# A change to a kernel

A Trainium2 kernel in raw Bass. Each change is traced through the code before it is run; then its result is given, and at the end why.

## The inputs

From the reference program:

~~~python
D_MODEL = 1024
BATCH = 1
SEQ = 256
DEPTH = 1
CHUNK = 64
Q_BLOCK = 128
POOL_WINDOWS = (2, 4, 8, 16)
N_POOL_GROUPS = len(POOL_WINDOWS)
POOL_WIDTH = D_MODEL // 2
POOL_GROUP = POOL_WIDTH // N_POOL_GROUPS
N_HEADS = 4
HEAD_DIM = D_MODEL // 16
V_HEAD_DIM = 2 * HEAD_DIM
QK_WIDTH = N_HEADS * 2 * HEAD_DIM
ATTN_WIDTH = N_HEADS * V_HEAD_DIM
ROT_DIM = HEAD_DIM // 4
ROPE_THETA = 500000.0
N_BRANCHES = 2
IN_WIDTH = POOL_WIDTH + 2 * QK_WIDTH + ATTN_WIDTH + N_BRANCHES * D_MODEL
N_EXPERTS = 32
TOP_K = 4
D_EXPERT = D_MODEL
SWIGLU_LIMIT = 7.0
SWIGLU_ALPHA = 1.702
NORM_EPS = 1e-6
kernel_name = "hybrid_pool_diffattn_moe_block"
_drawn_inputs = setup_inputs
def setup_inputs(seed: int = 0) -> dict:
    key = jax.random.key(seed)
    ks = jax.random.split(key, 26)
    f32 = jnp.float32
    nrm = lambda k, shape, sc: jax.random.normal(k, shape, f32) * sc
    L, D, E, F = DEPTH, D_MODEL, N_EXPERTS, D_EXPERT
    return {
        "x": nrm(ks[0], (BATCH, SEQ, D), 1.0),
        "mix_norm_g": 1.0 + nrm(ks[1], (L, D), 0.05),
        "w_in": nrm(ks[2], (L, D, IN_WIDTH), D ** -0.5),
        "b_branch_gate": nrm(ks[3], (L, N_BRANCHES * D), 0.02),
        "pool_w": nrm(ks[4], (L, N_POOL_GROUPS, POOL_GROUP, POOL_GROUP), POOL_GROUP ** -0.5),
        "pool_scale": 1.0 + nrm(ks[5], (L, POOL_WIDTH), 0.1),
        "pool_up": nrm(ks[6], (L, POOL_WIDTH, D), POOL_WIDTH ** -0.5),
        "q_norm_g": 1.0 + nrm(ks[7], (L, HEAD_DIM), 0.05),
        "k_norm_g": 1.0 + nrm(ks[8], (L, HEAD_DIM), 0.05),
        "lambda_q1": nrm(ks[9], (L, HEAD_DIM), 0.1),
        "lambda_k1": nrm(ks[10], (L, HEAD_DIM), 0.1),
        "lambda_q2": nrm(ks[11], (L, HEAD_DIM), 0.1),
        "lambda_k2": nrm(ks[12], (L, HEAD_DIM), 0.1),
        "subln_g": 1.0 + nrm(ks[13], (L, V_HEAD_DIM), 0.05),
        "attn_up": nrm(ks[14], (L, ATTN_WIDTH, D), ATTN_WIDTH ** -0.5),
        "w_out": nrm(ks[15], (L, D, D), D ** -0.5),
        "ffn_norm_g": 1.0 + nrm(ks[16], (L, D), 0.05),
        "router_w": nrm(ks[17], (L, D, E), D ** -0.5),
        "router_b": nrm(ks[18], (L, E), 0.01),
        "exp_w_gate": nrm(ks[19], (L, E, D, F), D ** -0.5),
        "exp_b_gate": nrm(ks[20], (L, E, F), 0.02),
        "exp_w_up": nrm(ks[21], (L, E, D, F), D ** -0.5),
        "exp_b_up": nrm(ks[22], (L, E, F), 0.02),
        "exp_w_down": nrm(ks[23], (L, E, F, D), F ** -0.5),
        "exp_b_down": nrm(ks[24], (L, E, D), 0.02),
    }
def setup_inputs(seed=0):
    import zlib
    import numpy as np
    out = dict(_drawn_inputs(seed))
    spreads = {}
    factors = {'b_branch_gate': 3.16,
     'lambda_k1': 5.419,
     'exp_b_gate': 7.054,
     'exp_b_up': 8.0,
     'exp_b_down': 6.691}
    for name, (base, spread) in spreads.items():
        noise = np.random.default_rng([zlib.crc32(name.encode()), seed]).standard_normal(out[name].shape)
        drawn = base * np.exp(spread * noise) if base else spread * noise
        out[name] = __import__('jax').numpy.asarray(drawn.astype(out[name].dtype))
    for name, factor in factors.items():
        out[name] = (out[name] * factor).astype(out[name].dtype)
    return out
~~~

## The kernel

This version passes the check below. Parts that the changes do not touch are left out, as marked.

~~~python
from contextlib import ExitStack
import numpy as np
import concourse.bass as bass
from concourse import mybir
ALU = mybir.AluOpType
ACT = mybir.ActivationFunctionType
AX = mybir.AxisListType
F32 = mybir.dt.float32
F32R = mybir.dt.float32r
BF16 = mybir.dt.bfloat16
I32 = mybir.dt.int32
P = 128
D = 1024
S = 256
NT = S // P
NC = D // P
# ... lines 17 to 23 left out
E = 32
# ... lines 25 to 31 left out
HALF = 512
# ... lines 33 to 37 left out
UNROLL = 5
STEPS = E // UNROLL - 1
PIECES_PER_EXPERT = 6
MATRICES = 3
HOLDS = 5
HOLD = 2 * PIECE
# ... lines 44 to 61 left out
def build(nc, A, consts, out):
    with ExitStack() as ctx:
        def sb(name, shape, dt=F32):
            return ctx.enter_context(nc.sbuf_tensor(name, shape, dt))
        def sem(name):
            return ctx.enter_context(nc.semaphore(name))
# ... lines 68 to 82 left out
        def part(n):
            at = taken[0]
            taken[0] += n
            assert taken[0] <= ARENA, taken[0]
            return arena[:, at:at + n]
        def rounded(at, n):
            return arena_r[:, at:at + n]
        places = {}
        hold_front = part(HOLD)
# ... lines 92 to 122 left out
        xt = part(NT * D).rearrange("p (t d) -> p t d", t=NT)
# ... lines 124 to 136 left out
        early_place = gate[:, 0:NC, :].rearrange("p c s -> p (c s)")
# ... lines 138 to 171 left out
        y_out = arena[:, places["x"]:places["x"] + NT * D].rearrange("p (t d) -> p t d", t=NT)
# ... lines 173 to 218 left out
        matrix_in = [sem(f"matrix_in{k}") for k in range(HOLDS)]
        lower_in = [sem(f"lower_in{k}") for k in range(HOLDS)]
# ... lines 221 to 228 left out
        piece_done = sem("piece_done")
# ... lines 230 to 234 left out
        mix_in = sem("mix_in")
        q_in = [sem(f"q_in{q}") for q in range(3)]
        mix_ready = sem("mix_ready")
        diag_ready = sem("diag_ready")
        filler_ready = sem("filler_ready")
        spread = sem("spread")
        normed_T = sem("normed_T")
        gain_in = sem("gain_in")
        par_in = sem("par_in")
        out_done = sem("out_done")
        dve_step = sem("dve_step")
        pool_step = sem("pool_step")
        cols_T = sem("cols_T")
        cols_ready = sem("cols_ready")
        x_sq = sem("x_sq")
        x_var = sem("x_var")
        x_std = sem("x_std")
        h_T = sem("h_T")
        hT_ready = sem("hT_ready")
        h_hi = sem("h_hi")
        h_lo = sem("h_lo")
        w_hi = sem("w_hi")
        w_lo = sem("w_lo")
        y_hi = sem("y_hi")
        strip_done = sem("strip_done")
        strip_free = [sem("strip_free0"), sem("strip_free1")]
        qk_var = sem("qk_var")
        qk_std = sem("qk_std")
        qk_ready = sem("qk_ready")
        qk_T = sem("qk_T")
        q_moved = sem("q_moved")
        k_moved = sem("k_moved")
        pooled = sem("pooled")
        scored = sem("scored")
        max_ready = sem("max_ready")
        exp_ready = sem("exp_ready")
        diff_ready = sem("diff_ready")
        diff_T = sem("diff_T")
        diffT_ready = sem("diffT_ready")
        o_done = sem("o_done")
        o_ready = sem("o_ready")
        o_var = sem("o_var")
        o_std = sem("o_std")
        o_normed = sem("o_normed")
        o_T = sem("o_T")
        o_hi = sem("o_hi")
        o_lo = sem("o_lo")
        merged = sem("merged")
        m_hi = sem("m_hi")
        m_lo = sem("m_lo")
        wo_done = sem("wo_done")
        x2_ready = sem("x2_ready")
        x2_sq = sem("x2_sq")
        x2_var = sem("x2_var")
        x2_std = sem("x2_std")
        x2_root = sem("x2_root")
        x2_T = sem("x2_T")
        logit_done = sem("logit_done")
        logit_first = sem("logit_first")
        top_ready = sem("top_ready")
        top_exp = sem("top_exp")
        rw_ready = sem("rw_ready")
        x2T_even = sem("x2T_even")
        x2T_odd = sem("x2T_odd")
        x2T_last = sem("x2T_last")
        part_done = sem("part_done")
        part_moved = sem("part_moved")
        counts_ready = sem("counts_ready")
        four_ready = sem("four_ready")
        mask_ready = sem("mask_ready")
        chosen_ready = sem("chosen_ready")
        rank_first = sem("rank_first")
        rank_done = sem("rank_done")
        rows_added = sem("rows_added")
        lam_exp = sem("lam_exp")
        lam_sum = sem("lam_sum")
        rounds_ready = sem("rounds_ready")
        comb_ready = sem("comb_ready")
        comb_T = sem("comb_T")
        weights_ready = sem("weights_ready")
        quarter_done = sem("quarter_done")
        quarter_in = [[sem(f"quarter_in{k}_{h}") for h in range(2)] for k in range(HOLDS)]
        last_quarter_in = sem("last_quarter_in")
        left_seats_in = sem("left_seats_in")
        right_cut_in = sem("right_cut_in")
        rows_down = sem("rows_down")
        pick_ready = sem("pick_ready")
        first_pick = sem("first_pick")
        gathered = sem("gathered")
        h_in_ready = sem("h_in_ready")
        g_ready = sem("g_ready")
        sig_ready = sem("sig_ready")
        act_ready = sem("act_ready")
        pick_T = sem("pick_T")
        pickT_ready = sem("pickT_ready")
        expert_step = sem("expert_step")
        hg_ready = sem("hg_ready")
        h_turned = sem("h_turned")
        act_T = sem("act_T")
        actT_ready = sem("actT_ready")
        y_ready = sem("y_ready")
        bias_in = sem("bias_in")
        bias_hi = sem("bias_hi")
        bias_ready = sem("bias_ready")
        scattered = sem("scattered")
        act_out_ready = sem("act_out_ready")
        dve_out_ready = sem("dve_out_ready")
        block = ctx.enter_context(nc.Block())
        w_in = A["w_in"][0].rearrange("(c p) n -> p c n", p=P)
        w_out = A["w_out"][0].rearrange("(c p) n -> p c n", p=P)
        def whole(w):
            return w.rearrange("(c p) n -> p c n", p=P)
        def cut(w, half):
            return w[:, :, HALF * half:HALF * (half + 1)]
        front = ([w_in[:, :, 512 + 512 * i:1024 + 512 * i] for i in range(3)] + [w_in[:, :, 0:512]]
                 + [w_in[:, :, 2048 + 512 * i:2560 + 512 * i] for i in range(2)]
                 + [whole(A["pool_up"][0])]
                 + [w_in[:, :, 3072 + 512 * i:3584 + 512 * i] for i in range(2)]
                 + [whole(A["attn_up"][0])] + [cut(w_out, 0), cut(w_out, 1)])
        Q_P, K_P, V_P, U_P, GA_P, PUP_P, GB_P, AUP_P, WO_P = 0, 1, 2, 3, 4, 6, 7, 9, 10
        FRONT = len(front)
        WO_ORDER = [(0, 0, 0), (1, 0, 0), (0, 1, 0), (1, 1, 0), (1, 1, 1)]
        QUARTER = HALF // 2
        def wo_count(t, half, part=0):
            return WO_ORDER.index((t, half, part)) + 1
        def wo_columns(t, half, part):
            return (HALF + QUARTER * part, QUARTER) if (t, half) == (1, 1) else (HALF * half, HALF)
        def wo_sum(t, half, part=0):
            bank = 4 if part else 4 + 2 * t + half
            return ps[:, bank, 0:wo_columns(t, half, part)[1]]
        HIS, H_SLOT = 3, 7
        SPLIT = [K_P, V_P, U_P, GA_P, GA_P + 1, PUP_P, GB_P, GB_P + 1, AUP_P, WO_P, WO_P + 1]
        def hi_slot(n):
            return LAND + SPLIT.index(n) % HIS
        GB1, WO1 = GB_P + 1, WO_P + 1
        ORDER = [GB1 % LAND, H_SLOT, AUP_P % LAND, hi_slot(AUP_P), WO_P % LAND, hi_slot(WO_P), WO1 % LAND, hi_slot(WO1)]
        LEFT_BY = [None, GB1, AUP_P, WO_P, WO1]
        assert sorted(ORDER) == list(range(SLOTS))
        seat = [ORDER.index(k) for k in range(SLOTS)]
        def as_chunks(ap, wide):
            return ap.rearrange("p (c n) -> p c n", c=4 if wide else NC)
        def front_slot(n, wide=False):
            return as_chunks(ring[:, seat[n % LAND], :], wide)
        def split_piece(n):
            return ring_r[seat[hi_slot(n)]][:], ring_r[seat[n % LAND]][:]
        def split_slot(n, wide=False):
            return tuple(as_chunks(ap, wide) for ap in split_piece(n))
        def by_columns(ap):
            return ap.rearrange("p (q c n) -> p c q n", q=2, c=NC)
        def hold(k):
            if k == 0:
                return hold_front.rearrange("p (h x) -> p h x", h=2)
            return ring[:, 2 * (k - 1):2 * k, :]
        def hold_chunks(k):
            return hold(k).rearrange("p h (c n) -> p h c n", c=4)
        def landings(k):
            return len([n for n in range(k, MATRICES * E, HOLDS) if n not in TAIL])
        PASS = MATRICES * UNROLL
        PAIR = MATRICES * (E - 2)
        FINE = E - 5
        GATE30, UP30, GATE31, DOWN30, UP31, DOWN31 = range(PAIR, PAIR + 6)
# ... lines 396 to 402 stand in the diff
            if n < PAIR:
                return divmod(n, MATRICES)
            return ((E - 2, 0), (E - 2, 1), (E - 1, 0), (E - 2, 2), (E - 1, 1), (E - 1, 2))[n - PAIR]
        h_split = tuple(ring_r[seat[H_SLOT]][:, NC * S * i:NC * S * (i + 1)].rearrange("p (c s) -> p c s", c=NC)
                        for i in range(2))
        PARTS = 4
        def lo_count(n, q):
            return PARTS * SPLIT.index(n) + q + 1
        def quarter(ap, q):
            return ap[:, PIECE // PARTS * q:PIECE // PARTS * (q + 1)]
        units = [(t, h) for t in range(NT) for h in range(HEADS)]
        STEPS_ATT = len(units) + 2
        strips = ([("qkv", i) for i in range(6)] + [("u", g) for g in range(NG)]
                  + [("gate", c) for c in range(NC - 1)] + [("group", i) for i in range(2)] + [("gate", NC - 1)]
                  + [("pup", c) for c in range(NC)] + [("gate", NC + c) for c in range(NC)]
                  + [("aup", c) for c in range(NC)])
        strip_no = {s: n for n, s in enumerate(strips)}
        def strip_bank(s):
            return ps[:, strip_no[s] % 2, :]
        def strip_wait(eng, s):
            eng.wait_ge(strip_done, strip_no[s] + 1)
        def strip_release(ins, s):
            ins.then_inc(strip_free[strip_no[s] % 2], 1)
        def strip_read(eng, s):
            eng.wait_ge(strip_free[strip_no[s] % 2], strip_no[s] // 2 + 1)
        def front_piece_free(eng, n):
            last = {Q_P: ("qkv", 1), K_P: ("qkv", 3), V_P: ("qkv", 5), U_P: ("u", 3), GA_P: ("gate", 3),
                    GA_P + 1: ("gate", 7), PUP_P: ("pup", NC - 1), GB_P: ("gate", 11), GB_P + 1: ("gate", 15),
                    AUP_P: ("aup", NC - 1)}
            if n in last:
                strip_wait(eng, last[n])
            else:
                eng.wait_ge(wo_done, wo_count(1, n - WO_P, n - WO_P))
        @block.sync
        def _(sp):
            def weights_of(n):
                return A[("exp_w_gate", "exp_w_up", "exp_w_down")[matrix(n)[1]]][0]
            def flat_rows(n, expert=None):
                src = weights_of(n).rearrange("e (p r) n -> p e (r n)", p=P)
                return src[:, bass.ds(matrix(n)[0] if expert is None else expert, 1), :].rearrange("p e x -> p (e x)")
            def by_halves(n, expert=None):
# ... lines 444 to 456 stand in the diff
                expert = base + in_pass
                if not halves:
                    sp.dma_start(hold(k).rearrange("p h x -> p (h x)"), flat_rows(n, expert)).then_inc(matrix_in[k], 16)
                    return
                src = by_halves(n, expert)
                if n in TAIL:
                    for signal, c0, c1 in zip(TAIL_IN[n], TAIL[n], TAIL[n][1:]):
                        if c0 == 4:
                            sp.wait_ge(piece_done, of_round + both_halves)
                        half, first = divmod(c0, 4)
                        columns = slice(D * first, D * (first + c1 - c0))
                        sp.dma_start(hold(k)[:, half, columns], src[:, half, columns]).then_inc(signal, 16)
                    return
                sp.dma_start(hold(k)[:, 0, :], src[:, 0, :]).then_inc(matrix_in[k], 16)
                sp.wait_ge(piece_done, of_round + both_halves)
                sp.dma_start(hold(k)[:, 1, :], src[:, 1, :]).then_inc(lower_in[k], 16)
            def load_first_holds():
                for n in range(1, HOLDS - 1):
                    front_piece_free(sp, LEFT_BY[n])
                    sp.dma_start(hold(n).rearrange("p h x -> p (h x)"), flat_rows(n)).then_inc(matrix_in[n], 16)
                last_seats = by_halves(HOLDS - 1)
                sp.wait_ge(wo_done, wo_count(1, 1, 0))
                sp.dma_start(hold(HOLDS - 1)[:, :, 0:2 * D], last_seats[:, :, 0:2 * D]).then_inc(left_seats_in, 16)
                sp.wait_ge(wo_done, wo_count(1, 1, 1))
                sp.dma_start(late_place, flat_rows(0)[:, 6 * D:]).then_inc(last_quarter_in, 16)
                sp.dma_start(hold(HOLDS - 1)[:, :, 2 * D:], last_seats[:, :, 2 * D:]).then_inc(matrix_in[HOLDS - 1], 16)
# ... lines 483 to 500 stand in the diff
                        load_matrix(r, step * UNROLL, n)
                for n in range(PASS * STEPS, MATRICES * E):
                    load_matrix(r, 0, n)
            sp.dma_start(xt[:, 0, :], A["x"][0, 0:P, :]).then_inc(x_in[0], 16)
            r0, src = rows[0]
            sp.dma_start(prow[r0:r0 + src.shape[0], :], src).then_inc(mix_in, 16)
            sp.dma_start(xt[:, 1, :], A["x"][0, P:S, :]).then_inc(x_in[1], 16)
            for q in range(3):
                sp.dma_start(front_slot(Q_P)[:, 2 * q:2 * q + 2, :], front[Q_P][:, 2 * q:2 * q + 2, :]).then_inc(q_in[q], 16)
            sp.dma_start(front_slot(Q_P)[:, 6:8, :], front[Q_P][:, 6:8, :]).then_inc(slot_in[Q_P % LAND], 16)
            for n, src in enumerate(front):
                if n == Q_P:
                    continue
                if n == V_P:
                    for dst, par in params:
                        sp.dma_start(dst, par).then_inc(par_in, 16)
                if n >= LAND:
                    front_piece_free(sp, n - LAND)
                if n == WO1:
                    land = by_columns(ring[:, seat[n % LAND], :])
                    sp.dma_start(land[:, :, 0, :], src[:, :, 0:QUARTER]).then_inc(slot_in[n % LAND], 16)
                    sp.dma_start(land[:, :, 1, :], src[:, :, QUARTER:]).then_inc(right_cut_in, 16)
                else:
                    sp.dma_start(front_slot(n, wide=src.shape[1] == 4), src).then_inc(slot_in[n % LAND], 16)
                if n == WO_P:
                    sp.wait_ge(o_T, NT)
                    whole_gate, halves_down = flat_rows(0), by_halves(HOLDS)
                    sp.dma_start(hold_front[:, 0:6 * D], whole_gate[:, 0:6 * D]).then_inc(matrix_in[0], 16)
                    sp.dma_start(hold(0)[:, 1, 2 * D:], halves_down[:, 1, 2 * D:]).then_inc(lower_in[0], 16)
                if n == GB_P + 1:
                    sp.wait_ge(qk_T, 4)
                    for row in range(4):
                        half = row // 2
                        rows_at = slice(E * row, E * (row + 1))
                        sp.dma_start(bias_raw[rows_at, 0, :], A["exp_b_gate"][0]).then_inc(bias_in, 16)
                        sp.dma_start(bias_raw[rows_at, 1, :], A["exp_b_up"][0]).then_inc(bias_in, 16)
                        sp.dma_start(down_raw[rows_at, :],
                                     A["exp_b_down"][0][:, HALF * half:HALF * (half + 1)]).then_inc(bias_in, 16)
                if n == WO_P + 1:
                    sp.wait_ge(bias_ready, 3)
                    for t in range(NT):
                        sp.dma_start(xt[:, t, :], A["x"][0, P * t:P * (t + 1), :]).then_inc(x_again, 16)
            load_first_holds()
            load_round(0)
            sp.wait_ge(rounds_ready, 1)
            rounds = sp.value_load(rounds_i[0:1, 0:1], min_val=1, max_val=ROUNDS)
            with sp.If(rounds > 1):
                with sp.Fori(1, rounds) as r:
                    for n in range(HOLDS):
                        load_matrix(r, 0, n)
                    load_round(r)
            for i, (t, half) in enumerate(((0, 0), (0, 1), (1, 1))):
                part_cols = slice(HALF * half, HALF * (half + 1))
                if half == 0:
                    sp.wait_ge(act_out_ready, t + 1)
                else:
                    sp.wait_ge(dve_out_ready, t + 1)
                sp.dma_start(out[0, P * t:P * (t + 1), part_cols], y_out[:, t, part_cols]).then_inc(out_done, 16)
            sp.wait_ge(out_done, 16 * 2 * NT)
        @block.tensor
        def _(pe):
            mm, tr = nc.tensor.matmul, nc.tensor.transpose
            ALL = slice(None)
            def piece_wait(n):
                pe.wait_ge(slot_in[n % LAND], 16 * (n // LAND + 1))
            def split_wait(n, q):
                pe.wait_ge(w_hi, PARTS * SPLIT.index(n) + q + 1)
                pe.wait_ge(w_lo, lo_count(n, q))
            def mm3(dst, a, b, start, stop):
                mm(dst, a[0], b[1], start=start, stop=False)
                mm(dst, a[1], b[0], start=False, stop=False)
                return mm(dst, a[0], b[0], start=False, stop=stop)
            def both(ops, *at):
                return tuple(ap[at] for ap in ops)
            def strip_start(s):
                n = strip_no[s]
                if n >= 2:
                    pe.wait_ge(strip_free[n % 2], n // 2)
            pe.wait_ge(filler_ready, 1)
            for _ in range(8):
# ... lines 581 to 604 left out
            for i, piece in enumerate((Q_P, K_P, V_P)):
                for t in range(NT):
# ... lines 607 to 611 left out
                    elif piece == K_P and t == 0:
# ... lines 613 to 706 left out
            def up(kind, piece, src):
                for m in range(NC):
                    strip_start((kind, m))
                    for k in range(4):
                        if m == 0:
                            split_wait(piece, k)
                        last = mm3(strip_bank((kind, m))[:, 0:S],
                                   both(split_slot(piece, wide=True), ALL, k, slice(P * m, P * (m + 1))),
                                   both(src, ALL, k), start=(k == 0), stop=(k == 3))
# ... lines 716 to 766 left out
                    last = tr(ps[:, 2 * t + q, P * c:P * (c + 1)],
                              xt[:, t, P * (4 * q + c):P * (4 * q + c + 1)], ident)
                last.then_inc(x2_T, 1)
            def turn_quarter(part):
                pe.wait_ge(x2_ready, wo_count(1, 1, part))
                if part:
                    pe.wait_ge(x2T_last, 1)
                for c in range(2 * part, 2 * part + 2):
                    last = tr(ps[:, 3, P * c:P * (c + 1)], xt[:, 1, P * (4 + c):P * (5 + c)], ident)
                last.then_inc(x2_T, 1)
            def logit_bank(t):
                return ps[:, 5 + 2 * t, 0:E]
            def fold_parts(t):
                if t == 0:
                    pe.wait_ge(part_moved, 1)
                last = mm(logit_bank(t), part_logit[:, P * t:P * (t + 1)], four_rows, start=True, stop=(t == 0))
                if t == 0:
                    last.then_inc(logit_first, 1)
            def token_logits(part):
                pe.wait_ge(x2T_last, part + 1)
                for c in range(4 + 2 * part, 6 + 2 * part):
                    last = mm(logit_bank(1), x2T[:, c, P:S], rw[:, c, :], start=False, stop=(c == NC - 1))
                return last
            def keep_clock(n):
                for _ in range(n):
                    mm(ps[:, 4, :], bias_rows[:, 0, 0:P], bias_rows[:, 1, :], start=True, stop=True)
            def gather_tile(t):
                by_half = xt[:, t, :].rearrange("q (p h c) -> q h p c", h=2, c=4)
                for half in range(2):
                    last = mm(ps[BLOCK * half:BLOCK * (half + 1), 6, :], pick[:, t, :], by_half[:, half],
                              start=(t == 0), stop=(t == NT - 1))
                return last
            def gather():
                gather_tile(0)
                gather_tile(1).then_inc(gathered, 1)
            def add_residual(t, half):
                mm(ps[:, 2 * t + half, :], ident, xt[:, t, HALF * half:HALF * (half + 1)],
                   start=False, stop=True, skip_group_check=True).then_inc(scattered, 1)
            project(0, 0)
            project(1, 0)
            turn_half(0, 0)
            project(0, 1)
            turn_half(1, 0)
            project(1, 1, 0, [(3, lambda: turn_half(0, 1)), (6, early_logits)])
            project(1, 1, 1, [(2, lambda: fold_parts(0)), (4, lambda: turn_quarter(0))])
            fold_parts(1)
            token_logits(0)
            turn_quarter(1)
            pe.wait_ge(counts_ready, 1)
            pe.wait_ge(chosen_ready, 1)
            tri, ones = counts[:, 0, :], counts[:, 1, :]
            mm(ps[:, 1, 0:E], tri, chosen[:, 0, :], start=True, stop=True).then_inc(rank_first, 1)
            pe.wait_ge(bias_ready, 3)
            keep_clock(1)
            token_logits(1).then_inc(logit_done, 1)
            pe.wait_ge(first_pick, 1)
            gather_tile(0)
            pe.wait_ge(chosen_ready, 2)
            mm(ps[:, 2, 0:E], ones, chosen[:, 0, :], start=True, stop=False)
            mm(ps[:, 2, 0:E], tri, chosen[:, 1, :], start=False, stop=True).then_inc(rank_done, 1)
            for t in range(NT):
                last = mm(ps[0:1, 0, 0:E], ones[:, 0:1], chosen[:, t, :], start=(t == 0), stop=(t == NT - 1))
            last.then_inc(rank_done, 1)
            keep_clock(2)
            def turn(bank, src):
                for c in range(4):
                    last = tr(ps[:, bank, P * c:P * (c + 1)], src[:, P * c:P * (c + 1)], ident)
                return last
            def scatter_tile(t, y, weights, signal=None, fresh=False):
                for half in range(2):
                    rows = slice(BLOCK * half, BLOCK * (half + 1))
                    last = mm(ps[:, 2 * t + half, :], weights[rows, P * t:P * (t + 1)], y[rows, :],
                              start=fresh, stop=True, skip_group_check=True)
                    if signal:
                        last.then_inc(signal, 1)
                return last
            def scatter(y, weights, signal=None, fresh=False):
                for t in range(NT):
                    last = scatter_tile(t, y, weights, signal, fresh)
                return last
# ... lines 847 to 852 stand in the diff
                        for chunk, work in between:
                            if 4 * half + c == chunk:
                                work()
                        if n in TAIL:
# ... lines 857 to 869 stand in the diff
                            elif halved(n, rolled=not isinstance(step, int)):
                                pe.wait_ge(lower_in[at], r * (16 * lowers(at, MATRICES * E)) + step * (16 * lowers(at, PASS))
                                           + 16 * lowers(at, n + 1))
# ... lines 873 to 880 stand in the diff
                            else:
                                moved = row.rearrange("q (p h c) -> q h p c", h=2, c=4)[:, to]
                            last = mm(ps[BLOCK * to:BLOCK * (to + 1), bank, :], src[:, c, half, :], moved,
                                      start=(fresh and half == 0 and c == 0), stop=(half == 1 and c == 3),
                                      skip_group_check=True)
                        if first_pass and n < HOLDS and c == 1:
                            last.then_inc(quarter_done, 1)
                    last.then_inc(piece_done, 1)
            def biases(k, bank, named):
                mm(ps[:, bank, :], named.rearrange("p h s -> p (h s)"), bias_rows[:, k, :],
                   start=True, stop=False, skip_group_check=True)
            def turn_weights(bank):
                for t in range(NT):
                    last = tr(ps[:, bank, P * t:P * (t + 1)], pickw[:, t].rearrange("p h s -> p (h s)"), ident)
                last.then_inc(pick_T, 1)
            def turn_choice():
                pe.wait_ge(comb_ready, 1)
                for t in range(NT):
                    last = tr(ps[:, 5, P * t:P * (t + 1)], comb_tab[:, t, :], ident)
                last.then_inc(comb_T, 1)
            def gate_and_up(r, step, n, i, first=False):
                if not first:
                    pe.wait_ge(h_in_ready, i + 1)
                biases(0, 4, next_e)
                if first:
                    pe.wait_ge(h_in_ready, 1)
                product(r, step, n, 4, h_in, [(4, turn_choice)] if first else ())
                if not first:
                    pe.wait_ge(y_ready, i + 1)
                pe.wait_ge(pickT_ready, i + 1)
                if n == GATE30:
                    scatter(y_e, pickT)
                biases(1, 5, next_e)
                product(r, step, n + 1, 5, h_in)
            def turns(i):
                pe.wait_ge(pick_ready, i + 2)
                gather()
                pe.wait_ge(expert_step, 2 * i + 2)
                turn_weights(5)
                pe.wait_ge(act_ready, i + 1)
                turn(7, act_out).then_inc(act_T, 1)
                pe.wait_ge(hg_ready, i + 2)
                turn(6, h_got).then_inc(h_turned, 1)
            def expert(r, step, j):
                i = r * E + step * UNROLL + j
                first = isinstance(r, int) and isinstance(step, int) and j == 0
                gate_and_up(r, step, MATRICES * j, i, first)
                turns(i)
                pe.wait_ge(actT_ready, i + 1)
                product(r, step, MATRICES * j + 2, 7, actT, fresh=True)
                if first:
                    pe.wait_ge(y_ready, 1)
                scatter(y_e, pickT, fresh=first).then_inc(rows_added, 1)
                if isinstance(r, int) and isinstance(step, int) and 0 <= j - UNROLL * STEPS < 2 * NT:
                    add_residual(*divmod(j - UNROLL * STEPS, 2))
            def last_pair(r):
                i = r * E + E - 2
                def turn_part(q, bank):
                    for c in range(2 * q, 2 * q + 2):
                        last = tr(ps[:, bank, P * c:P * (c + 1)], act_out[:, P * c:P * (c + 1)], ident)
                    return last
                gate_and_up(r, 0, GATE30, i)
                turns(i)
                pe.wait_ge(h_in_ready, i + 2)
                biases(0, 4, next_e)
                product(r, 0, GATE31, 4, h_in)
                pe.wait_ge(actT_ready, i + 1)
                product(r, 0, DOWN30, 7, actT, fresh=True)
                pe.wait_ge(weights_ready, r + 1)
                turn_weights(6)
                pe.wait_ge(pickT_ready, i + 2)
                biases(1, 5, next_e)
                product(r, 0, UP31, 5, h_in)
                pe.wait_ge(y_ready, i + 2)
                scatter_tile(0, y_e, pickT)
                pe.wait_ge(act_first, r + 1)
                turn_part(0, 4).then_inc(turn_first, 1)
                scatter_tile(1, y_e, pickT).then_inc(rows_down, 1)
                pe.wait_ge(act_ready, i + 2)
                pe.wait_ge(pickT_ready, i + 3)
# ... lines 961 to 965 left out
                def last_scatter(t, q):
                    at = slice(HALF // 2 * q, HALF // 2 * (q + 1))
                    for half in range(2):
                        rows = slice(BLOCK * half, BLOCK * (half + 1))
                        last = mm(ps[:, 2 * t + half, at], last_pickT[rows, P * t:P * (t + 1)], last_y[rows, at],
# ... lines 971 to 1005 left out
        def _(act):
            fn = nc.scalar.activation
            act.dma_start(con[:], consts).then_inc(con_in, 16)
            for r0, src in rows[1:]:
                act.dma_start(prow[r0:r0 + src.shape[0], :], src).then_inc(rows_in, 16)
# ... lines 1011 to 1137 left out
            def squares2(t, half, part=0):
# ... lines 1139 to 1142 left out
                at, width = wo_columns(t, half, part)
                fn(junk2[:, 0:width], xt[:, t, at:at + width], ACT.Square,
                   accum_out=ss2_last if part else ss2[:, t, half:half + 1]).then_inc(x2_sq, 1)
            def root2(t):
                act.wait_ge(x2_var, 2 * t + 1)
                act.wait_ge(x2_sq, wo_count(t, 1, t))
                fn(rstd[:, t:t + 1], ss2_last if t else ss2[:, 0, 1:2], ACT.Sqrt, scale=1.0 / D,
# ... lines 1150 to 1175 left out
            def expert(r, step, j):
                base = step * UNROLL
                done = r * E + base
# ... lines 1179 to 1184 left out
                act.wait_ge(piece_done, done * PIECES_PER_EXPERT + (PIECES_PER_EXPERT * j + 6))
                act.wait_ge(pick_T, done + (j + 1))
                act.wait_ge(rows_added, r * (E - 2) + base + (j + 1))
                nc.scalar.copy(pickT, ps[:, 5, 0:S]).then_inc(pickT_ready, 1)
                nc.scalar.copy(y_e, ps[:, 7, :]).then_inc(y_ready, 1)
            def last_pair(r):
# ... lines 1191 to 1202 left out
                act.wait_ge(piece_done, pieces + 2 * (DOWN30 + 1))
# ... lines 1204 to 1211 left out
                act.wait_ge(piece_done, pieces + 2 * (DOWN31 + 1))
# ... lines 1213 to 1233 left out
        def _(pool):
# ... lines 1235 to 1269 left out
            pool.wait_ge(piece_done, 2)
            gp.tensor_copy(y_e, bias_rows[:, 2, :].bitcast(F32)).then_inc(y_ready, 1)
        @block.vector
        def _(dve):
# ... lines 1274 to 1286 left out
            for t in range(NT):
                dve.wait_ge(x_sq, t + 1)
                v.tensor_scalar(var[:, t:t + 1], ss[:, t:t + 1], 1.0 / D, EPS, ALU.mult, ALU.add).then_inc(x_var, 1)
# ... lines 1290 to 1452 left out
            def residual(t, half, part=0):
                dve.wait_ge(wo_done, wo_count(t, half, part))
                at, width = wo_columns(t, half, part)
                z = xt[:, t, at:at + width]
                v.tensor_tensor(z, z, wo_sum(t, half, part), ALU.add).then_inc(x2_ready, 1)
            def first_half(t):
                dve.wait_ge(x2_sq, wo_count(t, 0))
                v.tensor_scalar(ss[:, t:t + 1], ss2[:, t, 0:1], 1.0 / D, EPS, ALU.mult, ALU.add).then_inc(x2_var, 1)
# ... lines 1461 to 1463 left out
            def third_quarter():
                dve.wait_ge(x2_var, 2)
                dve.wait_ge(x2_sq, wo_count(1, 1, 0))
                v.scalar_tensor_tensor(out=ss_more, in0=ss2[:, 1, 1:2], scalar=1.0 / D, in1=ss[:, 1:2], op0=ALU.mult,
# ... lines 1468 to 1552 left out
            def expert(r, step, j):
                base = step * UNROLL
                done = r * E + base
                dve.wait_ge(piece_done, done * PIECES_PER_EXPERT + (PIECES_PER_EXPERT * j + 2))
# ... lines 1557 to 1561 left out
                dve.wait_ge(piece_done, done * PIECES_PER_EXPERT + (PIECES_PER_EXPERT * j + 4))
                swiglu(done * 2 + (2 * j + 2))
                name_expert(next_e, base + (j + 1))
# ... lines 1565 to 1574 left out
            def last_pair(r):
                i = r * E + E - 2
                pieces = r * (E * PIECES_PER_EXPERT)
                dve.wait_ge(piece_done, pieces + 2 * (GATE30 + 1))
# ... lines 1579 to 1583 left out
                dve.wait_ge(piece_done, pieces + 2 * (UP30 + 1))
# ... lines 1585 to 1588 left out
                dve.wait_ge(piece_done, pieces + 2 * (GATE31 + 1))
# ... lines 1590 to 1593 left out
                dve.wait_ge(piece_done, pieces + 2 * (UP31 + 1))
# ... lines 1595 to 1625 left out
            for t in range(NT):
                dve.wait_ge(scattered, rounds * (2 * NT) + (2 * t + 2))
                v.tensor_copy(y_out[:, t, HALF:D], ps[:, 2 * t + 1, :]).then_inc(dve_out_ready, 1)
# ... lines 1629 to 1631 left out
def kernel(**inputs):
# ... lines 1633 to 1642 left out
    out = nc.dram_tensor("out", (1, S, D), F32, kind="ExternalOutput").ap()
# ... lines 1644 to 1646 left out
~~~

## The check

Each version is built for the chip and then run in the instruction-level simulator with its race detector on. The run must end, and the outputs must be finite and agree with the reference within bounds. A version can fail by a data race, a semaphore race, a deadlock, NaN or inf, wrong values, a read of memory that it has not written, or a refusal by the build. The simulator fills memory that was never written with NaN and refuses most reads of bytes that still belong to an earlier tile. The race detector takes semaphore waits and drains, with what follows from them, as order. Queue order serves between TensorE's matmuls and transposes, except in the row-tile case below; on another engine it does not order a compute instruction's write after an earlier compute instruction's read, whatever the distance. It also counts as data races, when nothing orders them, two engines on one PSUM bank and 32-partition quadrant, reads included; two matmuls from different row tiles of one tiling mode into one bank and quadrant; and two Pool instructions in which different Q7 cores both read or both write the same 16 partitions, the cores being counted from each operand's start partition. A wait on an engine's compute instruction covers its earlier compute instructions. Most reads of SBUF or PSUM bytes last written under another tensor's name are refused, padding included.

## Change 1, to the kernel above

~~~diff
--- before.py
+++ after.py
@@ -396,7 +396,17 @@
         TAIL = {UP31: (0, 4, 6, 8), DOWN31: (0, 2, 4, 6, 7, 8)}
         TAIL_IN = {UP31: up31_in, DOWN31: down31_in}
         def halved(n, rolled=False):
-            return not rolled and (HOLDS <= n < PASS or n >= MATRICES * FINE)
+            return not rolled and (HOLDS <= n <= 2 * HOLDS or n >= MATRICES * FINE)
+        def moved_up(n, q):
+            if (n, q) == (HOLDS, 0):
+                return early_place
+            if n % HOLDS == 0 and q:
+                k, p = 0, (0, 1, 3)[q - 1]
+            elif q:
+                k, p = n % HOLDS, q - 1
+            else:
+                k, p = (n - 1) % HOLDS, 2 if n % HOLDS == 1 else 3
+            return hold(k)[:, p // 2, 2 * D * (p % 2):2 * D * (p % 2 + 1)]
         def lowers(k, end):
             return len([n for n in range(k, end, HOLDS) if halved(n) and n not in TAIL])
         def matrix(n):
@@ -444,13 +454,17 @@
                 src = weights_of(n).rearrange("e (p h c) n -> p e h c n", p=P, h=2)
                 src = src[:, bass.ds(matrix(n)[0] if expert is None else expert, 1)]
                 return src.rearrange("p e h c n -> p h (e c n)")
+            def quarter_of(n, q):
+                return flat_rows(n)[:, 2 * D * q:2 * D * (q + 1)]
             def load_matrix(r, base, n):
                 k = n % HOLDS
                 in_pass, _m = matrix(n)
                 of_round = r * (E * PIECES_PER_EXPERT) + base * PIECES_PER_EXPERT
                 halves = halved(n, rolled=not isinstance(base, int))
                 first_half, both_halves = 2 * (n - HOLDS) + 1, 2 * (n - HOLDS) + 2
-                if n >= HOLDS or not isinstance(base, int):
+                if not isinstance(base, int):
+                    sp.wait_ge(piece_done, of_round + both_halves + 1)
+                elif n >= HOLDS:
                     sp.wait_ge(piece_done, of_round + (first_half if halves else both_halves))
                 else:
                     sp.wait_ge(piece_done, r * (E * PIECES_PER_EXPERT))
@@ -483,18 +497,36 @@
                 first_down = by_halves(HOLDS)
                 sp.dma_start(early_place, first_down[:, 0, 0:2 * D]).then_inc(quarter_in[0][0], 16)
                 sp.wait_ge(quarter_done, 1)
-                sp.dma_start(hold(0)[:, 0, 0:2 * D], first_down[:, 0, 2 * D:]).then_inc(matrix_in[0], 16)
-                sp.wait_ge(quarter_done, 2)
-                sp.dma_start(hold(0)[:, 1, 0:2 * D], first_down[:, 1, 0:2 * D]).then_inc(quarter_in[0][1], 16)
+                sp.dma_start(moved_up(HOLDS, 1), quarter_of(HOLDS, 1)).then_inc(matrix_in[0], 16)
+                sp.wait_ge(piece_done, 1)
+                sp.dma_start(moved_up(HOLDS, 2), quarter_of(HOLDS, 2)).then_inc(quarter_in[0][1], 16)
                 for n in range(HOLDS + 1, 2 * HOLDS):
-                    k, src = n % HOLDS, by_halves(n)
-                    for half in range(2):
-                        sp.wait_ge(quarter_done, 2 * k + half + 1)
-                        sp.dma_start(hold(k)[:, half, 0:2 * D], src[:, half, 0:2 * D]).then_inc(quarter_in[k][half], 16)
-                        sp.wait_ge(piece_done, 2 * k + half + 1)
-                        sp.dma_start(hold(k)[:, half, 2 * D:], src[:, half, 2 * D:]).then_inc((matrix_in, lower_in)[half][k], 16)
+                    k = n % HOLDS
+                    if k == 1:
+                        sp.wait_ge(quarter_done, 2)
+                    else:
+                        sp.wait_ge(piece_done, 2 * k)
+                    sp.dma_start(moved_up(n, 0), quarter_of(n, 0)).then_inc(quarter_in[k][0], 16)
+                    sp.wait_ge(quarter_done, 2 * k + 1)
+                    sp.dma_start(moved_up(n, 1), quarter_of(n, 1)).then_inc(matrix_in[k], 16)
+                    sp.wait_ge(piece_done, 2 * k + 1)
+                    sp.dma_start(moved_up(n, 2), quarter_of(n, 2)).then_inc(quarter_in[k][1], 16)
+                    sp.wait_ge(quarter_done, 2 * k + 2)
+                    sp.dma_start(moved_up(n, 3), quarter_of(n, 3)).then_inc(lower_in[k], 16)
+                sp.wait_ge(piece_done, 2 * HOLDS)
+                sp.dma_start(moved_up(2 * HOLDS, 0), quarter_of(2 * HOLDS, 0)).then_inc(quarter_in[0][0], 16)
+                sp.wait_ge(piece_done, 2 * HOLDS + 2)
+                sp.dma_start(hold_front[:, 0:4 * D], flat_rows(2 * HOLDS)[:, 2 * D:6 * D]).then_inc(matrix_in[0], 16)
+                sp.dma_start(moved_up(2 * HOLDS, 3), quarter_of(2 * HOLDS, 3)).then_inc(lower_in[0], 16)
+                for n in range(2 * HOLDS + 1, PASS):
+                    k = n % HOLDS
+                    sp.wait_ge(piece_done, 2 * (n - HOLDS) + 1)
+                    sp.dma_start(moved_up(n, 0), quarter_of(n, 0)).then_inc(quarter_in[k][0], 16)
+                    sp.wait_ge(piece_done, 2 * (n - HOLDS) + 2)
+                    sp.dma_start(hold(k).rearrange("p h x -> p (h x)")[:, 0:6 * D],
+                                 flat_rows(n)[:, 2 * D:]).then_inc(matrix_in[k], 16)
             def load_round(r):
-                for n in range(2 * HOLDS if isinstance(r, int) else HOLDS, PASS):
+                for n in range(PASS if isinstance(r, int) else HOLDS, PASS):
                     load_matrix(r, 0, n)
                 with sp.Fori(1, STEPS) as step:
                     for n in range(PASS):
@@ -847,6 +879,7 @@
             def product(r, step, n, bank, src, between=(), fresh=False):
                 at = n % HOLDS
                 first_pass = isinstance(r, int) and isinstance(step, int)
+                moved_on = first_pass and HOLDS <= n < 3 * HOLDS
                 by_quarters = first_pass and HOLDS <= n < 2 * HOLDS
                 for half in range(2):
                     for c in range(4):
@@ -857,13 +890,13 @@
                             for landed, c0 in zip(TAIL_IN[n], TAIL[n]):
                                 if 4 * half + c == c0:
                                     pe.wait_ge(landed, r * 16 + 16)
-                        if by_quarters and c == 0:
-                            pe.wait_ge(quarter_in[at][half], 16)
+                        if c == 0 and (by_quarters or moved_on and half == 0):
+                            pe.wait_ge(quarter_in[at][half], 16 * (n // HOLDS))
                         if n == HOLDS - 1 and first_pass and half == 0 and c == 0:
                             pe.wait_ge(left_seats_in, 16)
                         if n == 0 and first_pass and half == 1 and c == 2:
                             pe.wait_ge(last_quarter_in, 16)
-                        if n not in TAIL and c == (2 if by_quarters else 0):
+                        if n not in TAIL and c == (2 if moved_on else 0):
                             if half == 0:
                                 pe.wait_ge(matrix_in[at], r * (16 * landings(at)) + step * (16 * PASS // HOLDS)
                                            + 16 * (n // HOLDS + 1))
@@ -873,8 +906,8 @@
                         row = hold_chunks(at)[:, half, c, :]
                         if n == 0 and first_pass and half == 1 and c >= 2:
                             row = late_place[:, D * (c - 2):D * (c - 1)]
-                        elif n == HOLDS and first_pass and half == 0:
-                            row = early_place[:, D * c:D * (c + 1)] if c < 2 else hold_chunks(at)[:, 0, c - 2, :]
+                        elif moved_on:
+                            row = moved_up(n, 2 * half + c // 2)[:, D * (c % 2):D * (c % 2 + 1)]
                         for to in range(2):
                             if matrix(n)[1] == 2:
                                 moved = row[:, HALF * to:HALF * (to + 1)]
~~~

### Trace

1. The hunks, in order.
   - `halved` narrows from n 5..14 to 5..10 (81 and up are kept). `moved_up(n, q)` is new and maps the quarters of n 5..14 onto `early_place` and holds 0..4.
   - `quarter_of` is new. The rolled `load_matrix` wait becomes `both_halves + 1`.
   - The SP loads of n 5..14 are rewritten, touching `quarter_in`, `matrix_in`, `lower_in`, `quarter_done` and `piece_done`.
   - `load_round` starts at PASS = 15 in the first round.
   - `product` gains `moved_on` (5..14), new waits, and its row taken from `moved_up`.

2. Layout. A hold is 8·D columns, that is four places p0..p3 of 2·D. Both `flat_rows` and `by_halves` put row 8p+4h+c at column D·(4h+c), so quarter q is rows 2q and 2q+1.
   - n=5: q0 in `early_place`, q1..q3 in hold 0 p0, p1, p3.
   - n=6: q0 in hold 0 p2, q1..q3 in hold 1 p0..p2.
   - n=7: q0 in hold 1 p3. n=9: q0 in hold 3 p3, the rest in hold 4 p0..p2.
   - n=10: q0 in hold 4 p3, the rest in hold 0 p0, p1, p3.
   - n=14: q0 in hold 3 p3, the rest in hold 4 p0..p2.

   The reader uses `moved_up(n, 2 * half + c // 2)` with `c % 2`. Reader and writer agree, and n=5 q3 is the place already loaded by `hold(0)[:, 1, 2 * D:]`.

3. Is any place overwritten before its last read, n 5..9? Product n raises `piece_done` to 2n+1 and 2n+2. For n<5 `quarter_done` reaches the same values after c=1.
   - n=5 q1 to p0 waits `quarter_done` 1, and q2 to p1 waits `piece_done` 1.
   - n=6 q0 to hold 0 p2 waits `quarter_done` 2, after n=0 half 1 c=1. Its other quarters wait 3, 3 and 4.
   - n=7 q0 to hold 1 p3 waits `piece_done` 4.
   - n=9 q0 to hold 3 p3 waits 8, and its q3 to hold 4 p2 waits `quarter_done` 10.

   Each place is free at its write.

4. The same question for n 10..14. n=10 q0 to hold 4 p3 waits `piece_done` 10, when n=4 is finished. The rest wait 12, when n=5 is finished, and skip p2, where n=6 q0 lies. n=11 q0 to hold 0 p2 waits 13, after n=6 half 0, and `[0:6 * D]` of hold 1 waits 14 and spares p3. n=14 waits 19 and 20. No byte collision.

5. Rolled loads. Global matrix 15 into all of hold 0 waits 30 + 2·(0−5)+2+1 = 23, so n=11 half 0 has read hold 0 p2. Matrix 16 waits 25, covering n=12 q0. Matrix 18 waits 29, covering n=14 q0. Matrix 19 waits 31, product 15 half 0, whose load precedes it on SP. Matrix 75 is unrolled with base 0 and waits 2·70+2 = 142, which is enough because 70 and 71 use plain places. Neither an overwrite nor a cycle appears.

6. Do the counts of `matrix_in` and `lower_in` still match? `matrix_in[k]` gets three increments of 16 in the first pass, and n=10..14 wait 16·(2+1) = 48. `lower_in[0]` gets n=5 and n=10, and n=10 waits 16·`lowers(0, 11)` = 32. `lower_in[2]` gets only n=7, and the next user, n=82, waits 16·2 = 32. In later rounds n=11..14 load whole through `matrix_in` and the reader has no lower wait. The counts match.

7. Are increments on one semaphore ordered with its waits? `matrix_in[0]` for n=5 is issued after `quarter_done` 1, which follows PE's wait on n=0. `lower_in[0]` for n=10 follows `piece_done` 12, after n=5's lower wait. `quarter_in[k][0]` for n=11..14 follows `piece_done` 2(n−5)+1, which n−5 reaches only after its own `quarter_in` wait. Closed for k = 1..4.

8. `quarter_in[0][0]` remains. The first increment comes from `sp.dma_start(early_place, ...).then_inc(quarter_in[0][0], 16)`. The second comes from `sp.wait_ge(piece_done, 2 * HOLDS)` and then `moved_up(2 * HOLDS, 0)` with `.then_inc(quarter_in[0][0], 16)`. `piece_done` = 10 is the end of n=4. The only wait for the first DMA is PE's `pe.wait_ge(quarter_in[at][half], 16 * (n // HOLDS))` at n=5, value 16, reached after n=4.

9. Does anything else prove the `early_place` copy landed before the second is issued? Between them SP waits on `quarter_done` up to 10 and `piece_done` up to 10, all raised by products 0..4. Those read n=0..4 data under `matrix_in`, `left_seats_in` and `last_quarter_in`, never `quarter_in[0][0]`. Issue order on SP does not serve: the Trainium skill's page "DMA: Bandwidth & Descriptors" says completion is not FIFO per issuing engine, and that two DMAs in flight on one semaphore can fill a wait's count between them. So the n=10 quarter's increments are unordered with PE's wait for 16, which a mixture can meet. The wait of 12, which would have followed that PE wait, comes one DMA later. Before the change each `quarter_in` was incremented once, so this sharing is new.

10. Consequence for data: if the wait is met by the wrong increments, PE may read `early_place` unfilled, since no increment reliably identifies its copy. In the simulator's timing the early copy has probably landed long before n=4 ends, so values would likely be right and the run would end. The conflict is in the ordering, and that is what the detector judges.

11. Operands: SP copies are F32 to F32 with equal 2·D, 4·D or 6·D widths, and the `moved_up` row is [P, D] as before. Nothing here invites a refusal by the build.

12. Weighing: places, counts and liveness close. The single open place is `quarter_in[0][0]`, incremented for n=10 after `piece_done` 10 while n=5's wait for 16 is unordered with it. That holds on every schedule as an ordering fact, whereas stale data is only possible. The forecast is a semaphore race.

Verdict before the run: it fails with a semaphore race (chance of passing: 12 in 100).

### Result

The version failed with a semaphore race.

~~~text
SemaphoreRace: PE (I-2139) waits for semaphore $219 quarter_in0_0 >= 16, which can be met by SP (I-118) (incremented it to 16) and also by SP (I-156) (incremented it to 32): on hardware the wait may pass after either.
~~~

## Trying a fix

Step 8 found this: $219 is `quarter_in[0][0]`, PE I-2139 is product 5's wait for 16, and SP I-118 and I-156 are the n=5 and n=10 copies. I-156 must follow that wait; `piece_done` 11 proves it without another semaphore.

~~~diff
--- before.py
+++ after.py
@@ -514,5 +514,5 @@
                     sp.wait_ge(quarter_done, 2 * k + 2)
                     sp.dma_start(moved_up(n, 3), quarter_of(n, 3)).then_inc(lower_in[k], 16)
-                sp.wait_ge(piece_done, 2 * HOLDS)
+                sp.wait_ge(piece_done, 2 * HOLDS + 1)
                 sp.dma_start(moved_up(2 * HOLDS, 0), quarter_of(2 * HOLDS, 0)).then_inc(quarter_in[0][0], 16)
                 sp.wait_ge(piece_done, 2 * HOLDS + 2)
~~~

Product 5 raises `piece_done` to 11 only after its wait for 16, so the second increment is ordered after it. Every load product 5 needs is issued earlier on SP, hence no cycle. The other shared semaphores already follow their previous waits, and counts and places are unchanged. The remaining risk is a second fault hidden by the first, perhaps in left-out lines, since the detector stopped early; this weighs little. Chance of passing: 88 in 100.

The patched version passed the check.

The pass bears out that waiting for 11 orders matrix 10's first quarter after product 5's wait, and it showed no second fault in this run; on a chip it was not run. The patch cures the fault and keeps every place. It gives up one overlap: that copy into hold 4 no longer starts while product 5's first half runs, although the bytes are free at 10. A semaphore of its own would keep that release. The try's "I-156 must follow that wait" is stricter than the rule: it would also be enough to order I-156 after the increments of I-118, which the wait counted, for instance by an SP wait for 16 on `quarter_in[0][0]` before it.

## Why change 1 failed

The rule is the checker's, as its message states it: a wait that either of two increments can meet is a race. Where the increments that the wait counts are DMAs', as here, an increment that it does not count is safe only when ordered after that wait or after the increments it counted. Before the change `quarter_in[0][0]` had one increment, so its wait had one source.

A chip could be harmed. The Trainium skill's page "DMA: Bandwidth & Descriptors" says that the increments of two DMAs in flight can together fill a count. PE could then read `early_place` partly unfilled. The long gap makes that improbable; not run.

The trace in hindsight. The forecast was right. Steps 8 and 9 decided it: `piece_done` 10 comes before PE's wait for 16, and the wait for 12 stands one DMA too late. Step 7 holds for holds 1 to 4, where matrix 11's quarter, for one, waits for 13, which product 6 raises after its own `quarter_in` wait. Step 10's "has probably landed" is a guess on timing, which the message does not settle. The patched version keeps the places and counts, and all release waits but the one raised from 10 to 11. Its pass bears out steps 4 to 7 for the simulator, with that one wait changed.

To carry over. When a change makes a once-used DMA semaphore serve a second transfer, check that the second is issued only after something that follows the consumer's wait for the first, or after the first transfer's own increments. The end of the product just before that consumer proves neither by itself.
